# A change to a kernel

A Trainium2 kernel in Tile. Each change is traced through the code before it is run; then its result is given, and at the end why.

## The reference

~~~python
import jax, jax.numpy as jnp
from jax import lax
import numpy as np
D_MODEL = 1024
BATCH = 1
SEQ = 512
DEPTH = 2
N_META = 16
N_A_LAYERS = DEPTH // 2
N_B_LAYERS = DEPTH - N_A_LAYERS
POOL_WINDOWS = (2, 4, 8, 16)
POOL_GROUP = D_MODEL // len(POOL_WINDOWS)
SB_HEADS = 16
SB_HEAD_DIM = D_MODEL // SB_HEADS
Q_BLOCK = 128
PEER_HEADS = 8
PEER_N_KEYS = 128
PEER_N_EXPERTS = PEER_N_KEYS * PEER_N_KEYS
PEER_TOPK = 16
PEER_QUERY_DIM = 256
PEER_HALF = PEER_QUERY_DIM // 2
PEER_CHUNK = 16
EPS = 1e-6
kernel_name = "yoco_pool_stickbreak_peer"
def rmsnorm(x, g):
    xf = x.astype(jnp.float32)
    y = xf * lax.rsqrt(jnp.mean(xf * xf, axis=-1, keepdims=True) + EPS)
    return (y * g.astype(jnp.float32)).astype(x.dtype)
def pool_mixer(h, w_pool, scale):
    L = h.shape[1]
    hf = h.astype(jnp.float32)
    pos = jnp.arange(L)
    outs = []
    for g, w in enumerate(POOL_WINDOWS):
        hg = hf[..., g * POOL_GROUP:(g + 1) * POOL_GROUP]
        c = jnp.cumsum(hg, axis=1)
        c_prev = jnp.pad(c, ((0, 0), (w, 0), (0, 0)))[:, :L]
        cnt = jnp.minimum(pos + 1, w).astype(jnp.float32)[None, :, None]
        pooled = ((c - c_prev) / cnt - hg).astype(h.dtype)
        outs.append(jnp.einsum('bsc,cd->bsd', pooled, w_pool[g]))
    return jnp.concatenate(outs, axis=-1) * scale
def stick_breaking(q, k, v):
    B, L, H, dh = q.shape
    pad = (-L) % Q_BLOCK
    Lp = L + pad
    nblk = Lp // Q_BLOCK
    pw = ((0, 0), (pad, 0), (0, 0), (0, 0))
    qb = jnp.pad(q, pw).reshape(B, nblk, Q_BLOCK, H, dh).transpose(1, 0, 3, 2, 4)
    kp = jnp.pad(k, pw).transpose(0, 2, 1, 3)
    vp = jnp.pad(v, pw).transpose(0, 2, 1, 3)
    key_pos = jnp.arange(Lp)
    key_real = key_pos >= pad
    scale = SB_HEAD_DIM ** -0.5
    def block(args):
        q_blk, i = args
        q_pos = i * Q_BLOCK + jnp.arange(Q_BLOCK)
        z = jnp.einsum('bhqd,bhkd->bhqk', q_blk, kp,
                       preferred_element_type=jnp.float32) * scale
        valid = (key_pos[None, :] < q_pos[:, None]) & key_real[None, :]
        log_keep = jnp.where(valid, jax.nn.log_sigmoid(-z), 0.0)
        after = lax.cumsum(log_keep, axis=3, reverse=True) - log_keep
        log_w = jax.nn.log_sigmoid(z) + after
        wgt = jnp.where(valid, jnp.exp(log_w), 0.0)
        return jnp.einsum('bhqk,bhkd->bqhd', wgt.astype(v.dtype), vp)
    out = lax.map(block, (qb, jnp.arange(nblk)))
    out = out.transpose(1, 0, 2, 3, 4).reshape(B, Lp, H * dh)
    return out[:, pad:]
def peer(h, w_query, sub_keys, u, v):
    B, L, D = h.shape
    nchunk = L // PEER_CHUNK
    hc = h.reshape(B, nchunk, PEER_CHUNK, D).transpose(1, 0, 2, 3)
    def chunk(hx):
        q = jnp.einsum('btd,dq->btq', hx, w_query).reshape(
            B, PEER_CHUNK, PEER_HEADS, 2, PEER_HALF)
        s = jnp.einsum('bthpc,hpnc->bthpn', q, sub_keys,
                       preferred_element_type=jnp.float32)
        top_s, top_i = lax.top_k(s, PEER_TOPK)
        cand_s = (top_s[..., 0, :, None] + top_s[..., 1, None, :]).reshape(
            B, PEER_CHUNK, PEER_HEADS, PEER_TOPK * PEER_TOPK)
        cand_i = (top_i[..., 0, :, None] * PEER_N_KEYS + top_i[..., 1, None, :]).reshape(
            B, PEER_CHUNK, PEER_HEADS, PEER_TOPK * PEER_TOPK)
        best_s, best_pos = lax.top_k(cand_s, PEER_TOPK)
        expert = jnp.take_along_axis(cand_i, best_pos, axis=-1)
        gate = jax.nn.softmax(best_s, axis=-1)
        u_sel = jnp.take(u, expert, axis=0)
        v_sel = jnp.take(v, expert, axis=0)
        act = jax.nn.gelu(jnp.einsum('btd,bthkd->bthk', hx, u_sel,
                                     preferred_element_type=jnp.float32), approximate=False)
        return jnp.einsum('bthk,bthkd->btd', (gate * act).astype(h.dtype), v_sel)
    y = lax.map(chunk, hc)
    return y.transpose(1, 0, 2, 3).reshape(B, L, D)
def setup_inputs(seed: int = 0) -> dict:
    key = jax.random.key(seed)
    ks = jax.random.split(key, 16)
    f = jnp.float32
    D = D_MODEL
    nrm = lambda k, shape, s: jax.random.normal(k, shape, f) * s
    return {
        "x": jax.random.normal(ks[0], (BATCH, SEQ, D), f),
        "meta_tokens": nrm(ks[1], (N_META, D), 1.0),
        "norm_mix": 1.0 + nrm(ks[2], (DEPTH, D), 0.02),
        "norm_ffn": 1.0 + nrm(ks[3], (DEPTH, D), 0.02),
        "pool_w": nrm(ks[4], (N_A_LAYERS, len(POOL_WINDOWS), POOL_GROUP, POOL_GROUP), POOL_GROUP ** -0.5),
        "pool_scale": 0.5 + nrm(ks[5], (N_A_LAYERS, D), 0.05),
        "kv_norm": 1.0 + nrm(ks[6], (D,), 0.02),
        "w_kv": nrm(ks[7], (D, 2 * D), D ** -0.5),
        "k_norm": 1.0 + nrm(ks[8], (SB_HEAD_DIM,), 0.02),
        "w_q": nrm(ks[9], (N_B_LAYERS, D, D), D ** -0.5),
        "q_norm": 1.0 + nrm(ks[10], (N_B_LAYERS, SB_HEAD_DIM), 0.02),
        "w_o": nrm(ks[11], (N_B_LAYERS, D, D), D ** -0.5),
        "peer_wq": nrm(ks[12], (DEPTH, D, PEER_HEADS * PEER_QUERY_DIM), D ** -0.5),
        "peer_keys": nrm(ks[13], (DEPTH, PEER_HEADS, 2, PEER_N_KEYS, PEER_HALF), PEER_HALF ** -0.5),
        "peer_u": nrm(ks[14], (DEPTH, PEER_N_EXPERTS, D), D ** -0.5),
        "peer_v": nrm(ks[15], (DEPTH, PEER_N_EXPERTS, D), 0.25),
    }
def reference(x, meta_tokens, norm_mix, norm_ffn, pool_w, pool_scale, kv_norm, w_kv, k_norm,
              w_q, q_norm, w_o, peer_wq, peer_keys, peer_u, peer_v):
    B = x.shape[0]
    meta = jnp.broadcast_to(meta_tokens[None].astype(x.dtype), (B, N_META, D_MODEL))
    h = jnp.concatenate([meta, x], axis=1)
    L = h.shape[1]
    k_sh = None
    v_sh = None
    for layer in range(DEPTH):
        hn = rmsnorm(h, norm_mix[layer])
        if layer < N_A_LAYERS:
            mix = pool_mixer(hn, pool_w[layer], pool_scale[layer])
        else:
            j = layer - N_A_LAYERS
            q = jnp.einsum('bld,de->ble', hn, w_q[j]).reshape(B, L, SB_HEADS, SB_HEAD_DIM)
            q = rmsnorm(q, q_norm[j])
            mix = jnp.einsum('ble,ed->bld', stick_breaking(q, k_sh, v_sh), w_o[j])
        h = h + mix
        h = h + peer(rmsnorm(h, norm_ffn[layer]), peer_wq[layer], peer_keys[layer],
                     peer_u[layer], peer_v[layer])
        if layer == N_A_LAYERS - 1:
            kv = jnp.einsum('bld,de->ble', rmsnorm(h, kv_norm), w_kv)
            k_sh = rmsnorm(kv[..., :D_MODEL].reshape(B, L, SB_HEADS, SB_HEAD_DIM), k_norm)
            v_sh = kv[..., D_MODEL:].reshape(B, L, SB_HEADS, SB_HEAD_DIM)
    return h[:, N_META:]
_drawn_inputs = setup_inputs
def setup_inputs(seed=0):
    import zlib
    import numpy as np
    out = dict(_drawn_inputs(seed))
    spreads = {}
    factors = {'norm_mix': 2.785, 'kv_norm': 3.449, 'k_norm': 6.424, 'q_norm': 6.15}
    for name, (base, spread) in spreads.items():
        noise = np.random.default_rng([zlib.crc32(name.encode()), seed]).standard_normal(out[name].shape)
        drawn = base * np.exp(spread * noise) if base else spread * noise
        out[name] = __import__('jax').numpy.asarray(drawn.astype(out[name].dtype))
    for name, factor in factors.items():
        out[name] = (out[name] * factor).astype(out[name].dtype)
    return out
~~~

## The kernel

This version passes the check below. Parts that the changes do not touch are left out, as marked.

~~~python
from contextlib import ExitStack
import concourse.bass as bass
import concourse.tile as tile
from concourse import mybir
from concourse._compat import with_exitstack
from concourse.masks import make_identity
F32 = mybir.dt.float32
F32R = mybir.dt.float32r
F16 = mybir.dt.float16
BF = mybir.dt.bfloat16
I32 = mybir.dt.int32
U32 = mybir.dt.uint32
AF = mybir.ActivationFunctionType
ALU = mybir.AluOpType
AX = mybir.AxisListType
PSUM = bass.MemoryType.PSUM
DRAM = bass.MemoryType.DRAM
P = 128
D = 1024
KC = D // P
S = 512
NT = S // P
NM = 16
H = 8
# ... lines 25 to 27 left out
AH = 16
DH = 64
EPS = 1e-6
LOWEST = -3.0e38
GSCALE = 32768.0
# ... lines 33 to 41 left out
@with_exitstack
def trunk_kernel(ctx: ExitStack, tc: tile.TileContext, x, meta, norm_mix, norm_ffn, pool_w, pool_scale,
                 kv_norm, w_kv, k_norm, w_q, q_norm, w_o, peer_wq, peer_keys, peer_ut, peer_uv, out):
    nc = tc.nc
    v, sc, pe, gp, sy = nc.vector, nc.scalar, nc.tensor, nc.gpsimd, nc.sync
    cp = ctx.enter_context(tc.tile_pool(name="cp", bufs=1))
    dram = ctx.enter_context(tc.tile_pool(name="dram", bufs=1, space=DRAM))
    def const(shape, dt, name):
        return cp.tile(shape, dt, name=name)
    ident = const([P, P], F32, "ident")
    make_identity(nc, ident)
    iota_f = const([P, P], F32, "iota_f")
    gp.iota(iota_f, pattern=[[1, P]], base=0, channel_multiplier=0, allow_small_or_imprecise_dtypes=True)
    iota_x = const([P, P, TG], F16, "iota_x")
    v.tensor_copy(iota_x, iota_f.unsqueeze(2).to_broadcast([P, P, TG]))
    iota_b = const([P, TK], BF, "iota_b")
    v.tensor_copy(iota_b, iota_f[:, :TK])
    mhalf = const([P, 8], F32, "mhalf")
    gp.memset(mhalf, -0.5)
    hx = [const([P, D], F32, f"hx{i}") for i in range(NT)]
    hm = const([P, D], F32, "hm")
    for i in range(NT):
        sy.dma_start(hx[i], x[0, i * P:(i + 1) * P, :])
    sy.dma_start(hm, meta)
    def bcast_row(pool, row, name, **kw):
        n = row.shape[-1]
# ... lines 68 to 95 stand in the diff
                kk = 4 * b + k
                pe.transpose(pt[:, k, :], xn[:, kk * P:(kk + 1) * P], ident)
            hs = hi[:, 4 * b:4 * b + 4, i * P:(i + 1) * P]
            sc.activation(hs, pt, AF.Copy)
            v.tensor_sub(lo[:, 4 * b:4 * b + 4, i * P:(i + 1) * P], pt, hs.bitcast(F32))
    def transposed_meta(psp, xn, dst):
        pt = psp.tile([P, 4, P], F32, name="pt", bufs=2)
        pm = pt.rearrange("p a b -> p (a b)")[:, :KC * NM].rearrange("p (k t) -> p k t", k=KC)
        for k in range(KC):
            pe.transpose(pm[:, k, :], xn[:NM, k * P:(k + 1) * P], ident[:NM, :NM])
        v.tensor_copy(dst, pm)
    def mm3(ps, whi, wlo, xhi, xlo, kc):
        for k in range(kc):
            pe.matmul(ps, whi(k), xhi(k), start=k == 0, stop=False)
            pe.matmul(ps, whi(k), xlo(k), start=False, stop=False)
# ... lines 111 to 177 stand in the diff
        nd = len(dense)
        c0 = len(gathered) * P
        ND = nd * P
        NB = ND // TB
        gout = dram.tile([P, NB, NK, TB], F32, name=f"gout{layer}")
        aout = [dram.tile([P, ND], F32, name=f"aout{layer}_{j}") for j in range(NK)]
        with ExitStack() as cl:
            kp = cl.enter_context(tc.tile_pool(name="kp", bufs=1))
            hn_nat = {}
            hi = kp.tile([P, KC, S], F32R, name="hn_hi")
            lo = kp.tile([P, KC, S], F32R, name="hn_lo")
            xtm = kp.tile([P, KC, NM], F32, name="hn_m") if with_meta else None
            keep = set(gathered) | ({NT} if with_meta else set())
# ... lines 191 to 208 stand in the diff
            psu = cl.enter_context(tc.tile_pool(name="psu", bufs=2, space=PSUM))
            gr = cl.enter_context(tc.tile_pool(name="gr", bufs=1))
            paced, vmark, amark, pmark = [], [], [], []
            def load_w(src):
                w = up.tile([P, KC, P], F32, name="w32", bufs=W32)
                sy.dma_start(w, src)
                whi = up.tile([P, KC, P], F32R, name="w_hi", bufs=2)
                wlo = up.tile([P, KC, P], F32R, name="w_lo", bufs=2)
                amark.append(sc.activation(whi, w, AF.Copy))
                paced.append(gp.tensor_sub(wlo, w, whi.bitcast(F32)))
                return w, whi, wlo
            def u_step(j, spill):
                w, whi, wlo = load_w(peer_ut[layer, j])
                ps = psu.tile([P, S], F32, name="psu")
                pmark.append(mm3(ps[:, :ND], lambda k: whi[:, k, :], lambda k: wlo[:, k, :],
                                 lambda k: hi[:, k, c0:], lambda k: lo[:, k, c0:], KC))
                ac = up.tile([P, ND], F32, name="ac", bufs=4)
                sc.activation(ac, ps[:, :ND], AF.Gelu)
                if spill:
                    sc.dma_start(aout[j], ac)
                return ac
            def gather_rows(i, h, i1, i2, gate, ns, acc, first):
                ef = gr.tile([P, TK], F32, name="ef", bufs=2)
                v.tensor_scalar(ef, i1, float(NK), float(layer * NE), ALU.mult, ALU.add)
                ei = gr.tile([P, TK], I32, name=f"ei{i}_{h}")
                v.tensor_add(ei, ef, i2)
                def fetch(s0):
                    pair = []
                    for q in range(2):
                        row = gr.tile([P, 2 * D], F32, name="row", bufs=4)
# ... lines 239 to 244 left out
                def dot(pair):
                    dots = gr.tile([P, 2], F32, name="dots", bufs=2)
                    for q in range(2):
                        prod = gr.tile([P, D], BF, name="prod")
                        with tc.issue_after(vmark[-1].ins):
                            v.scalar_tensor_tensor(prod, pair[q][:, :D], 1.0, hn_nat[i], ALU.mult, ALU.mult,
                                                   accum_out=dots[:, q:q + 1])
# ... lines 252 to 279 left out
            with ExitStack() as c1:
                tp = c1.enter_context(tc.tile_pool(name="tp", bufs=1))
                ps1 = c1.enter_context(tc.tile_pool(name="ps1", bufs=2, space=PSUM))
# ... lines 283 to 361 left out
                with tc.tile_pool(name="qp", bufs=1) as qp:
# ... lines 363 to 375 left out
                            qt = qp.tile([P, S], F32, name="qt", bufs=3)
# ... lines 377 to 415 left out
                def build_gates(n, i1, i2, gate):
# ... lines 417 to 444 left out
                    for t0 in range(0, P, TG):
# ... lines 446 to 453 left out
                        waiting.append((t0, ab))
# ... lines 455 to 483 left out
            with tc.tile_pool(name="vp", bufs=2) as vp, tc.tile_pool(name="psv", bufs=1, space=PSUM) as psv:
# ... lines 485 to 498 left out
                def v_step(j):
# ... lines 500 to 518 left out
                    whi = vp.tile([P, ND], F32R, name="wt_hi")
                    wlo = vp.tile([P, ND], F32R, name="wt_lo")
                    sc.activation(whi, wt, AF.Copy)
                    vmark.append(v.tensor_sub(wlo, wt, whi.bitcast(F32)))
                    for n in range(nd):
                        ts = slice(n * P, (n + 1) * P)
                        for wp, vq, st, en in ((whi, vhi, j == vs[0], False), (whi, vlo, False, False),
                                               (wlo, vhi, False, j == vs[-1])):
                            for half in range(2):
                                pe.matmul(y[n][half], wp[:, ts], vq[:, half * 512:(half + 1) * 512],
# ... lines 529 to 532 left out
                    else:
                        v_step(j)
                    tu += ucost
                    while tr < tu and row_step():
                        tr += ROW_PERIOD[1] / 4
                while row_step():
                    pass
                for n, i in enumerate(dense):
                    for half in range(2):
                        cs = slice(half * 512, (half + 1) * 512)
                        v.tensor_add(hx[i][:, cs], hx[i][:, cs], y[n][half])
            if with_meta:
                rp = cl.enter_context(tc.tile_pool(name="rp", bufs=1))
                rps = cl.enter_context(tc.tile_pool(name="rps", bufs=1, space=PSUM))
                pi = rp.tile([P, 1], I32, name="pi")
                gp.iota(pi, pattern=[[0, 1]], base=0, channel_multiplier=1)
                pj = rp.tile([P, 1], I32, name="pj")
                v.tensor_scalar(pj, pi, NM - 1, None, ALU.bitwise_and)
                pf = rp.tile([P, 1], F32, name="pf")
                v.tensor_copy(pf, pj)
                rr = rp.tile([P, H, NM], F32, name="rr")
                v.tensor_scalar(rr, iota_f[:, :NM].unsqueeze(1).to_broadcast([P, H, NM]), pf, None,
                                ALU.is_equal)
                for half in range(2):
                    cs = slice(half * 512, (half + 1) * 512)
# ... lines 558 to 605 stand in the diff
            gq = kvp.tile([P, 1], F32, name="gq")
            for t, src in ((gk, k_norm), (gq, q_norm[0])):
                for half in range(2):
# ... lines 609 to 716 stand in the diff
    peer(0, True)
    attention()
    peer(1, False)
    for i in range(NT):
        sy.dma_start(out[0, i * P:(i + 1) * P, :], hx[i])
def kernel(x, meta_tokens, norm_mix, norm_ffn, pool_w, pool_scale, kv_norm, w_kv, k_norm,
           w_q, q_norm, w_o, peer_wq, peer_keys, peer_u, peer_v):
    import numpy as np
    import concourse.bacc as bacc
    from concourse.bass_utils import run_bass_kernel_spmd
    ins = dict(
        x=x,
        meta=np.tile(meta_tokens, (H, 1)),
        norm_mix=norm_mix, norm_ffn=norm_ffn, pool_w=pool_w, pool_scale=pool_scale,
        kv_norm=kv_norm, w_kv=w_kv, k_norm=k_norm, w_q=w_q, q_norm=q_norm, w_o=w_o,
        peer_wq=np.asarray(peer_wq).reshape(2, KC, P, 2 * H, P).transpose(0, 3, 2, 1, 4),
        peer_keys=np.asarray(peer_keys).reshape(2, 2 * H, NK, P).transpose(0, 3, 1, 2),
        peer_ut=np.asarray(peer_u).reshape(2, NK, NK, KC, P).transpose(0, 1, 4, 3, 2),
        peer_uv=np.concatenate([peer_u, peer_v], axis=2).reshape(2 * NE, 2 * D),
    )
    nc = bacc.Bacc("TRN2", target_bir_lowering=False, num_devices=1)
    arrays, args = {}, []
    for name, a in ins.items():
        a = np.ascontiguousarray(a)
        arrays[f"in_{name}_dram"] = a
        args.append(nc.dram_tensor(f"in_{name}_dram", a.shape, mybir.dt.from_np(a.dtype),
                                   kind="ExternalInput").ap())
    out = nc.dram_tensor("out_0_dram", (1, S, D), F32, kind="ExternalOutput").ap()
# ... lines 745 to 748 left out
~~~

## The check

Each version is built for the chip and then run in the instruction-level simulator with its race detector on. The run must end, and the outputs must be finite and agree with the reference within bounds. A version can fail by a data race, a semaphore race, a deadlock, NaN or inf, wrong values, a read of memory that it has not written, or a refusal by the build. The simulator fills memory that was never written with NaN and refuses most reads of bytes that still belong to an earlier tile. Tile gives a tile its slot at its first write; tiles of one tag take their slots in the order in which the code first writes them, while other ready work may be reordered; a deadlock over slots is found when the kernel is built.

## Change 1, to the kernel above

~~~diff
--- before.py
+++ after.py
@@ -68,28 +68,15 @@
         t = pool.tile([P, n], F32, name=name, **kw)
         sy.dma_start(t, bass.AP(tensor=row.tensor, offset=row.offset, ap=[[0, P], [1, n]]))
         return t
-    def rstd_of(pool, tiles):
-        ss = pool.tile([P, 8], F32, name="ss")
+    def rstd_of(pool, t):
         junk = pool.tile([P, D], BF, name="junk")
-        for i, t in enumerate(tiles):
-            sc.activation(junk, t, AF.Square, accum_out=ss[:, i:i + 1])
-        n = len(tiles)
-        va = pool.tile([P, 8], F32, name="va")
-        gp.tensor_scalar(va[:, :n], ss[:, :n], 1.0 / D, EPS, ALU.mult, ALU.add)
-        r = pool.tile([P, 8], F32, name="rstd")
-        gp.tensor_tensor(r[:, :n], va[:, :n], mhalf[:, :n], ALU.pow)
+        ss = pool.tile([P, 2], F32, name="ss")
+        sc.activation(junk, t, AF.Square, accum_out=ss[:, 0:1])
+        gp.tensor_scalar(ss[:, 1:2], ss[:, 0:1], 1.0 / D, EPS, ALU.mult, ALU.add)
+        r = pool.tile([P, 1], F32, name="rstd")
+        gp.tensor_tensor(r, ss[:, 1:2], mhalf[:, :1], ALU.pow)
         return r
-    def normed(pool, t, r, i, g, **kw):
-        o = pool.tile([P, D], F32, name="xn", **kw)
-        v.scalar_tensor_tensor(o, t, r[:, i:i + 1], g, ALU.mult, ALU.mult)
-        return o
-    def split(pool, src, shape, name, lo_eng=None, bufs=None):
-        hi = pool.tile(shape, F32R, name=name + "_hi", bufs=bufs)
-        lo = pool.tile(shape, F32R, name=name + "_lo", bufs=bufs)
-        sc.activation(hi, src, AF.Copy)
-        (lo_eng or v).tensor_sub(lo, src, hi.bitcast(F32))
-        return hi, lo
-    def transposed_split(pool, psp, xn, hi, lo, i):
+    def transposed_split(psp, xn, hi, lo, i):
         for b in range(2):
             pt = psp.tile([P, 4, P], F32, name="pt", bufs=2)
             for k in range(4):
@@ -111,67 +98,74 @@
             last = pe.matmul(ps, wlo(k), xhi(k), start=False, stop=k == kc - 1)
         return last
     def pool_mixer():
-        with tc.tile_pool(name="pm", bufs=1) as sp, tc.tile_pool(name="pmps", bufs=2, space=PSUM) as psp:
-            g = bcast_row(sp, norm_mix[0], "gmix")
-            scale = bcast_row(sp, pool_scale[0], "pscale")
-            pw = sp.tile([P, 4, 2, 256], F32, name="pw")
+        with tc.tile_pool(name="pm", bufs=1) as s1, tc.tile_pool(name="pm2", bufs=2) as sp, \
+                tc.tile_pool(name="pmps", bufs=2, space=PSUM) as psp:
+            g = bcast_row(s1, norm_mix[0], "gmix")
+            scale = bcast_row(s1, pool_scale[0], "pscale")
+            pw = s1.tile([P, 4, 2, 256], F32, name="pw")
             sy.dma_start(pw, pool_w[0].rearrange("g (c p) d -> p g c d", p=P))
             L = S + NM
-            xt = sp.tile([P, KC, L], F32, name="xt")
-            tiles = hx + [hm]
-            r = rstd_of(sp, tiles)
-            for i in range(NT):
-                xn = normed(sp, hx[i], r, i, g, bufs=2)
+            rc = s1.tile([P, 4, NM], F32, name="rc")
+            for gi in range(4):
+                w = 2 << gi
+                for t in range(w):
+                    gp.memset(rc[:, gi, t:t + 1], 1.0 / min(t + 1, w))
+            sums = [s1.tile([P, KC, L], F32, name=f"sum{gi}") for gi in range(5)]
+            pooled = s1.tile([P, KC, L], F32, name="pooled")
+            rep = s1.tile([P, KC, H, NM], F32, name="rep")
+            def normed_t(t, n, cols):
+                r = rstd_of(sp, t)
+                xn = sp.tile([P, D], F32, name="xn")
+                v.scalar_tensor_tensor(xn, t, r, g, ALU.mult, ALU.mult)
                 for b in range(2):
                     pt = psp.tile([P, 4, P], F32, name="pt")
                     for k in range(4):
                         kk = 4 * b + k
-                        pe.transpose(pt[:, k, :], xn[:, kk * P:(kk + 1) * P], ident)
-                    sc.activation(xt[:, 4 * b:4 * b + 4, NM + i * P:NM + (i + 1) * P], pt, AF.Copy)
-            xnm = normed(sp, hm, r, NT, g, bufs=2)
-            transposed_meta(psp, xnm, xt[:, :, :NM])
-            rc = sp.tile([P, 4, NM], F32, name="rc")
-            for gi in range(4):
-                w = 2 << gi
-                for t in range(w):
-                    gp.memset(rc[:, gi, t:t + 1], 1.0 / min(t + 1, w))
-            src = xt
-            bufs2 = [sp.tile([P, KC, L], F32, name="wa"), sp.tile([P, KC, L], F32, name="wb")]
-            pt_ = sp.tile([P, KC, L], F32, name="pooled")
-            for gi in range(4):
-                w = 2 << gi
-                h = w // 2
-                dst = bufs2[gi % 2]
-                k0 = 2 * gi
-                v.tensor_copy(dst[:, k0:, :h], src[:, k0:, :h])
-                v.tensor_add(dst[:, k0:, h:], src[:, k0:, h:], src[:, k0:, :L - h])
-                ks = slice(k0, k0 + 2)
-                t0 = sp.tile([P, 2, NM], F32, name="t0")
-                v.tensor_tensor(t0[:, :, :w], dst[:, ks, :w],
-                                rc[:, gi, :w].unsqueeze(1).to_broadcast([P, 2, w]), ALU.mult)
-                v.tensor_sub(pt_[:, ks, :w], t0[:, :, :w], xt[:, ks, :w])
-                v.scalar_tensor_tensor(pt_[:, ks, w:], dst[:, ks, w:], 1.0 / w, xt[:, ks, w:],
-                                       ALU.mult, ALU.subtract)
-                src = dst
-            pm_rep = sp.tile([P, KC, H, NM], F32, name="pmrep")
-            v.tensor_copy(pm_rep, pt_[:, :, :NM].unsqueeze(2).to_broadcast([P, KC, H, NM]))
-            for i in range(NT + 1):
+                        pe.transpose(pt[:, k, :n], xn[:n, kk * P:(kk + 1) * P], ident[:n, :n])
+                    sc.activation(sums[0][:, 4 * b:4 * b + 4, cols], pt[:, :, :n], AF.Copy)
+            def pool_cols(a, b):
+                for gi in range(4):
+                    w = 2 << gi
+                    h = w // 2
+                    src, dst = sums[gi], sums[gi + 1]
+                    k0 = 2 * gi
+                    ks = slice(k0, k0 + 2)
+                    if a == 0:
+                        v.tensor_copy(dst[:, k0:, :h], src[:, k0:, :h])
+                        v.tensor_add(dst[:, k0:, h:b], src[:, k0:, h:b], src[:, k0:, :b - h])
+                        t0 = sp.tile([P, 2, NM], F32, name="t0")
+                        v.tensor_tensor(t0[:, :, :w], dst[:, ks, :w],
+                                        rc[:, gi, :w].unsqueeze(1).to_broadcast([P, 2, w]), ALU.mult)
+                        v.tensor_sub(pooled[:, ks, :w], t0[:, :, :w], sums[0][:, ks, :w])
+                        if b > w:
+                            v.scalar_tensor_tensor(pooled[:, ks, w:b], dst[:, ks, w:b], 1.0 / w,
+                                                   sums[0][:, ks, w:b], ALU.mult, ALU.subtract)
+                    else:
+                        v.tensor_add(dst[:, k0:, a:b], src[:, k0:, a:b], src[:, k0:, a - h:b - h])
+                        v.scalar_tensor_tensor(pooled[:, ks, a:b], dst[:, ks, a:b], 1.0 / w,
+                                               sums[0][:, ks, a:b], ALU.mult, ALU.subtract)
+            def mix(t, lhsT):
                 for half in range(2):
                     ps = psp.tile([P, 512], F32, name="pmix")
                     for gg in range(2):
                         gi = 2 * half + gg
                         for c in range(2):
-                            if i < NT:
-                                lhsT = pt_[:, 2 * gi + c, NM + i * P:NM + (i + 1) * P]
-                            else:
-                                lhsT = pm_rep[:, 2 * gi + c].rearrange("p g t -> p (g t)")
-                            pe.matmul(ps[:, gg * 256:(gg + 1) * 256], lhsT, pw[:, gi, c, :],
+                            pe.matmul(ps[:, gg * 256:(gg + 1) * 256], lhsT(2 * gi + c), pw[:, gi, c, :],
                                       start=c == 0, stop=c == 1)
                     cs = slice(half * 512, (half + 1) * 512)
-                    mx = sp.tile([P, 512], F32, name="mx", bufs=2)
+                    mx = sp.tile([P, 512], F32, name="mx")
                     v.tensor_mul(mx, ps, scale[:, cs])
-                    t = hx[i] if i < NT else hm
                     gp.tensor_add(t[:, cs], t[:, cs], mx)
+            normed_t(hm, NM, slice(0, NM))
+            pool_cols(0, NM)
+            v.tensor_copy(rep, pooled[:, :, :NM].unsqueeze(2).to_broadcast([P, KC, H, NM]))
+            for i in range(NT):
+                cols = slice(NM + i * P, NM + (i + 1) * P)
+                normed_t(hx[i], P, cols)
+                pool_cols(cols.start, cols.stop)
+                mix(hx[i], lambda k: pooled[:, k, cols])
+                if i == 0:
+                    mix(hm, lambda k: rep[:, k].rearrange("p g t -> p (g t)"))
     def peer(layer, with_meta):
         gathered = list(GATHERED)
         dense = [i for i in range(NT) if i not in gathered]
@@ -191,18 +185,18 @@
             for i in keep:
                 hn_nat[i] = kp.tile([P, D], F32, name=f"hnat{i}")
             ym = kp.tile([P, D], F32, name="ym") if with_meta else None
-            with tc.tile_pool(name="pn", bufs=1) as sp, tc.tile_pool(name="pnps", bufs=2, space=PSUM) as psp:
-                g = bcast_row(sp, norm_ffn[layer], "gffn")
+            with tc.tile_pool(name="pn", bufs=2) as sp, tc.tile_pool(name="pnps", bufs=2, space=PSUM) as psp:
+                g = bcast_row(sp, norm_ffn[layer], "gffn", bufs=1)
                 tiles = hx + ([hm] if with_meta else [])
-                r = rstd_of(sp, tiles)
                 for i, t in enumerate(tiles):
+                    r = rstd_of(sp, t)
                     if i in keep:
                         xn = hn_nat[i]
                     else:
                         xn = sp.tile([P, D], F32, name="xn", bufs=2)
-                    v.scalar_tensor_tensor(xn, t, r[:, i:i + 1], g, ALU.mult, ALU.mult)
+                    v.scalar_tensor_tensor(xn, t, r, g, ALU.mult, ALU.mult)
                     if i < NT:
-                        transposed_split(sp, psp, xn, hi, lo, i)
+                        transposed_split(psp, xn, hi, lo, i)
                     else:
                         transposed_meta(psp, xn, xtm)
             up = cl.enter_context(tc.tile_pool(name="up", bufs=1))
@@ -558,48 +552,14 @@
                     ps = rps.tile([P, 512], F32, name=f"rps{half}")
                     pe.matmul(ps, rr.rearrange("p g t -> p (g t)"), ym[:, cs], start=True, stop=True)
                     v.tensor_add(hm[:, cs], hm[:, cs], ps)
-    def norm_transposed(sp, psp, gain, hi, lo, metas=None):
-        g = bcast_row(sp, gain, "gkv", bufs=2)
-        tiles = hx + ([hm] if metas is not None else [])
-        r = rstd_of(sp, tiles)
-        for i, t in enumerate(tiles):
-            xn = normed(sp, t, r, i, g, bufs=2)
-            if i < NT:
-                transposed_split(sp, psp, xn, hi, lo, i)
-            else:
-                pt = psp.tile([P, 4, P], F32, name="pt", bufs=2)
-                pm = pt.rearrange("p a b -> p (a b)")[:, :KC * NM].rearrange("p (k t) -> p k t", k=KC)
-                for k in range(KC):
-                    pe.transpose(pm[:, k, :], xn[:NM, k * P:(k + 1) * P], ident[:NM, :NM])
-                sc.activation(metas[0], pm, AF.Copy)
-                v.tensor_sub(metas[1], pm, metas[0].bitcast(F32))
-    def load_half(sp, src):
-        w = sp.tile([P, KC, 512], F32, name="wn32", bufs=2)
-        sy.dma_start(w, src.rearrange("(k p) n -> p k n", p=P))
-        whi = sp.tile([P, KC, 512], F32R, name="wn_hi", bufs=1)
-        wlo = sp.tile([P, KC, 512], F32R, name="wn_lo", bufs=1)
-        sc.activation(whi, w, AF.Copy)
-        v.tensor_sub(wlo, w, whi.bitcast(F32))
-        return whi, wlo
-    def head_normed(sp, psp, ps, n, dstT, half, gcol, cols):
-        sq = sp.tile([P, 512], F32, name="sq", bufs=2)
-        sc.activation(sq[:n], ps[:n], AF.Square)
-        ss = sp.tile([P, 8], F32, name="hss", bufs=2)
-        v.tensor_reduce(ss[:n], sq[:n].rearrange("p (h c) -> p h c", c=DH), AX.X, ALU.add)
-        gp.tensor_scalar(ss[:n], ss[:n], 1.0 / DH, EPS, ALU.mult, ALU.add)
-        rs = sp.tile([P, 8], F32, name="hrs", bufs=2)
-        gp.tensor_tensor(rs[:n], ss[:n], mhalf[:n], ALU.pow)
-        kn = sp.tile([P, 512], F32, name="kn", bufs=2)
-        v.tensor_tensor(kn[:n].rearrange("p (h c) -> p h c", c=DH), ps[:n].rearrange("p (h c) -> p h c", c=DH),
-                        rs[:n].unsqueeze(2).to_broadcast([n, 8, DH]), ALU.mult)
-        pt = psp.tile([P, 4, P], F32, name="pt", bufs=2)
-        for q in range(4):
-            pe.transpose(pt[:, q, :n], kn[:n, q * P:(q + 1) * P], ident[:n, :n])
-        return sc.activation(dstT[:, 4 * half:4 * half + 4, cols], pt[:, :, :n], AF.Copy, scale=gcol)
+    CW = 256
+    HC = CW // DH
     def attention():
         with ExitStack() as ca:
             kvp = ca.enter_context(tc.tile_pool(name="kvp", bufs=1))
-            kt = kvp.tile([P, KC, NM + S], F32, name="kt")
+            kz = kvp.tile([P, KC, 2, S], F32, name="kz")
+            gp.memset(kz, 0.0)
+            kzm = kvp.tile([P, KC, P], F32, name="kzm")
             qt = kvp.tile([P, KC, S], F32, name="qt")
             vv = [kvp.tile([P, D], F32, name=f"vv{i}") for i in range(NT + 1)]
             gk = kvp.tile([P, 1], F32, name="gk")
@@ -609,108 +569,195 @@
                     sy.dma_start(t[half * DH:(half + 1) * DH, :],
                                  bass.AP(tensor=src.tensor, offset=src.offset, ap=[[1, DH], [1, 1]]))
             v.tensor_scalar(gq, gq, DH ** -0.5, None, ALU.mult)
-            with tc.tile_pool(name="kvw", bufs=1) as sp, tc.tile_pool(name="kvps", bufs=2, space=PSUM) as psp:
-                for which in ("kv", "q"):
-                    hi = sp.tile([P, KC, S], F32R, name="n_hi")
-                    lo = sp.tile([P, KC, S], F32R, name="n_lo")
-                    metas = None
-                    if which == "kv":
-                        metas = (sp.tile([P, KC, NM], F32R, name="m_hi"), sp.tile([P, KC, NM], F32R, name="m_lo"))
-                    norm_transposed(sp, psp, kv_norm if which == "kv" else norm_mix[1], hi, lo, metas)
-                    for quarter in range(4 if which == "kv" else 2):
-                        src = w_kv if which == "kv" else w_q[0]
-                        whi, wlo = load_half(sp, src[:, quarter * 512:(quarter + 1) * 512])
-                        for i in range(NT + (which == "kv")):
-                            n = P if i < NT else NM
-                            ps = psp.tile([P, 512], F32, name="pp", bufs=3)
-                            if i < NT:
-                                xh = lambda k: hi[:, k, i * P:(i + 1) * P]
-                                xl = lambda k: lo[:, k, i * P:(i + 1) * P]
-                            else:
-                                xh = lambda k: metas[0][:, k, :]
-                                xl = lambda k: metas[1][:, k, :]
-                            mm3(ps[:n], xh, xl, lambda k: whi[:, k, :], lambda k: wlo[:, k, :], KC)
-                            if which == "q":
-                                last = head_normed(sp, psp, ps, n, qt, quarter, gq, slice(i * P, (i + 1) * P))
-                            elif quarter < 2:
-                                cols = slice(NM + i * P, NM + (i + 1) * P) if i < NT else slice(0, NM)
-                                head_normed(sp, psp, ps, n, kt, quarter, gk, cols)
-                            else:
-                                sc.activation(vv[i][:n, (quarter - 2) * 512:(quarter - 1) * 512], ps[:n], AF.Copy)
+            own = kvp.tile([P, AH], F32, name="own")
+            pi = kvp.tile([P, 1], I32, name="pi")
+            gp.iota(pi, pattern=[[0, 1]], base=0, channel_multiplier=1)
+            pj = kvp.tile([P, 1], I32, name="pj")
+            v.tensor_scalar(pj, pi, 4, None, ALU.logical_shift_right)
+            pf = kvp.tile([P, 1], F32, name="pf")
+            v.tensor_copy(pf, pj)
+            for g in range(2):
+                v.tensor_scalar(own[:, 8 * g:8 * g + 8], iota_f[:, :8], pf, None, ALU.is_equal)
+            with tc.tile_pool(name="kvw", bufs=2) as sp, tc.tile_pool(name="kvc", bufs=1) as s1, \
+                    tc.tile_pool(name="kvps", bufs=4, space=PSUM) as psp:
+                gkv = s1.tile([P, KC], F32, name="gkv")
+                gmx = s1.tile([P, KC], F32, name="gmx")
+                for t, src in ((gkv, kv_norm), (gmx, norm_mix[1])):
+                    sy.dma_start(t, bass.AP(tensor=src.tensor, offset=src.offset, ap=[[1, P], [P, KC]]))
+                hi = s1.tile([P, KC, S + P], F32R, name="n_hi")
+                lo = s1.tile([P, KC, S + P], F32R, name="n_lo")
+                for i, t in enumerate(hx + [hm]):
+                    r = rstd_of(sp, t)
+                    xn = sp.tile([P, D], F32, name="xn")
+                    v.tensor_scalar(xn, t, r, None, ALU.mult)
+                    transposed_split(psp, xn, hi, lo, i)
+                def load_chunk(src, c, g):
+                    w = sp.tile([P, KC, CW], F32, name="wn32")
+                    sy.dma_start(w, src[:, c * CW:(c + 1) * CW].rearrange("(k p) n -> p k n", p=P))
+                    whi = sp.tile([P, KC, CW], F32R, name="wn_hi")
+                    wlo = sp.tile([P, KC, CW], F32R, name="wn_lo")
+                    for k in range(KC):
+                        sc.activation(whi[:, k], w[:, k], AF.Copy, scale=g[:, k:k + 1])
+                        v.scalar_tensor_tensor(wlo[:, k], w[:, k], g[:, k:k + 1], whi[:, k].bitcast(F32),
+                                               ALU.mult, ALU.subtract)
+                    return whi, wlo
+                def project(i, w):
+                    ps = psp.tile([P, CW], F32, name="pp")
+                    cols = slice(i * P, (i + 1) * P)
+                    mm3(ps, lambda k: hi[:, k, cols], lambda k: lo[:, k, cols],
+                        lambda k: w[0][:, k, :], lambda k: w[1][:, k, :], KC)
+                    return ps
+                def head_normed(i, c, ps, which):
+                    sq = sp.tile([P, CW], F32, name="sq")
+                    sc.activation(sq, ps, AF.Square)
+                    ss = sp.tile([P, 8], F32, name="hss")
+                    v.tensor_reduce(ss[:, :HC], sq.rearrange("p (h c) -> p h c", c=DH), AX.X, ALU.add)
+                    gp.tensor_scalar(ss[:, :HC], ss[:, :HC], 1.0 / DH, EPS, ALU.mult, ALU.add)
+                    rs = sp.tile([P, 8], F32, name="hrs")
+                    gp.tensor_tensor(rs[:, :HC], ss[:, :HC], mhalf[:, :HC], ALU.pow)
+                    if which == "k" and i == NT:
+                        gp.tensor_mul(rs[:, :HC], rs[:, :HC], own[:, c * HC:(c + 1) * HC])
+                    kn = sp.tile([P, CW], F32, name="kn")
+                    v.tensor_tensor(kn.rearrange("p (h c) -> p h c", c=DH), ps.rearrange("p (h c) -> p h c", c=DH),
+                                    rs[:, :HC].unsqueeze(2).to_broadcast([P, HC, DH]), ALU.mult)
+                    pt = psp.tile([P, 4, P], F32, name="pt", bufs=2)
+                    for q in range(2):
+                        pe.transpose(pt[:, q, :], kn[:, q * P:(q + 1) * P], ident)
+                    prs = slice(2 * c, 2 * c + 2)
+                    cols = slice(i * P, (i + 1) * P)
+                    if which == "q":
+                        return sc.activation(qt[:, prs, cols], pt[:, :2], AF.Copy, scale=gq)
+                    if i == NT:
+                        return sc.activation(kzm[:, prs, :], pt[:, :2], AF.Copy, scale=gk)
+                    v.tensor_scalar(kz[DH:, prs, 1, cols], pt[DH:, :2], gk[DH:], None, ALU.mult)
+                    return sc.activation(kz[:DH, prs, 0, cols], pt[:DH, :2], AF.Copy, scale=gk[:DH])
+                for c in range(D // CW):
+                    for which, src, base, g, n in (("k", w_kv, 0, gkv, NT + 1), ("q", w_q[0], 0, gmx, NT)):
+                        w = load_chunk(src, c, g)
+                        for i in range(n):
+                            head_normed(i, c, project(i, w), which)
+                for c in range(D // CW):
+                    w = load_chunk(w_kv, D // CW + c, gkv)
+                    cs = slice(c * CW, (c + 1) * CW)
+                    for i in range(NT + 1):
+                        ps = project(i, w)
+                        if i < NT:
+                            last = sc.activation(vv[i][:, cs], ps, AF.Copy)
+                        else:
+                            v.tensor_tensor(vv[i][:, cs].rearrange("p (h c) -> p h c", c=DH),
+                                            ps.rearrange("p (h c) -> p h c", c=DH),
+                                            own[:, c * HC:(c + 1) * HC].unsqueeze(2).to_broadcast([P, HC, DH]),
+                                            ALU.mult)
             op = ca.enter_context(tc.tile_pool(name="op", bufs=1))
             ohi = op.tile([P, KC, S], F32R, name="o_hi")
             olo = op.tile([P, KC, S], F32R, name="o_lo")
-            with tc.tile_pool(name="at", bufs=2) as sp, tc.tile_pool(name="atc", bufs=1) as sc1, \
-                    tc.tile_pool(name="atps", bufs=5, space=PSUM) as psz, \
-                    tc.tile_pool(name="atpo", bufs=2, space=PSUM) as pso:
-                ntri = sc1.tile([P, P], F32, name="ntri")
+            with tc.tile_pool(name="at", bufs=3) as sp, tc.tile_pool(name="atc", bufs=1) as s1, \
+                    tc.tile_pool(name="atps", bufs=4, space=PSUM) as psz, \
+                    tc.tile_pool(name="atpo", bufs=2, space=PSUM) as pso, \
+                    tc.tile_pool(name="atpm", bufs=1, space=PSUM) as psm:
+                ntri = s1.tile([P, P], F32, name="ntri")
                 gp.memset(ntri, -1.0)
                 gp.affine_select(out=ntri, in_=ntri, pattern=[[-1, P]], compare_op=ALU.is_ge, fill=0.0,
                                  base=0, channel_multiplier=1)
-                nones = sc1.tile([P, P], F32, name="nones")
+                nones = s1.tile([P, P], F32, name="nones")
                 gp.memset(nones, -1.0)
-                negm = sc1.tile([P, P], F32, name="negm")
-                gp.memset(negm, 0.0)
-                gp.affine_select(out=negm, in_=negm, pattern=[[1, P]], compare_op=ALU.is_ge, fill=-1.0e30,
-                                 base=-1, channel_multiplier=-1)
+                ntrim = s1.tile([P, P], F32, name="ntrim")
+                v.tensor_tensor(ntrim.rearrange("p (h t) -> p h t", t=NM), ntri.rearrange("p (h t) -> p h t", t=NM),
+                                own[:, :8].unsqueeze(2).to_broadcast([P, 8, NM]), ALU.mult)
+                nsel = s1.tile([P, 8, 8, NM], F32, name="nsel")
+                gp.memset(nsel, 0.0)
+                for h in range(8):
+                    gp.memset(nsel[:, h, h, :], -1.0)
                 with tc.issue_after(last.ins):
                     tables = sc.preload_act_table_set("natural_log_exp_and_others")
+                def soft(z, wd):
+                    r = sp.tile([P, 512], F32, name="r")[:, :wd]
+                    e = sp.tile([P, 512], F32, name="e")[:, :wd]
+                    spl = sp.tile([P, 512], F32, name="spl", bufs=4)[:, :wd]
+                    v.tensor_scalar(r, z, 0.0, None, ALU.max)
+                    v.scalar_tensor_tensor(e, r, -2.0, z, ALU.mult, ALU.add)
+                    sc.activation(e, e, AF.Exp)
+                    sc.activation(e, e, AF.Ln, bias=1.0)
+                    gp.tensor_add(spl, r, e)
+                    return spl
+                def diagonal(t):
+                    gp.affine_select(out=t[:, :P], in_=t[:, :P], pattern=[[1, P]], compare_op=ALU.is_ge,
+                                     fill=0.0, base=-1, channel_multiplier=-1)
+                def more(out, lhsT, rhs):
+                    pe.matmul(out, lhsT, rhs, start=False, stop=True, skip_group_check=True)
                 with tc.issue_after(tables.ins):
-                    for hd in range(AH):
-                        pr, base = hd // 2, DH * (hd % 2)
-                        hs = slice(base, base + DH)
-                        ws = {}
-                        run = None
-                        for kb in range(NT - 1, -2, -1):
-                            n = P if kb >= 0 else NM
-                            q0 = max(kb, 0) * P
-                            wd = S - q0
-                            kcols = slice(NM + kb * P, NM + (kb + 1) * P) if kb >= 0 else slice(0, NM)
-                            zt = psz.tile([P, 512], F32, name="z")
-                            z = zt[:n, :wd]
-                            pe.matmul(z, kt[hs, pr, kcols], qt[hs, pr, q0:], start=True, stop=True)
-                            e = sp.tile([P, 512], F32, name="e")[:n, :wd]
-                            spl = sp.tile([P, 512], F32, name="spl")[:n, :wd]
-                            sc.activation(e, z, AF.Abs)
-                            sc.activation(e, e, AF.Exp, scale=-1.0)
-                            sc.activation(e, e, AF.Ln, bias=1.0)
-                            v.scalar_tensor_tensor(spl, z, 0.0, e, ALU.max, ALU.add)
-                            if kb >= 0:
-                                gp.affine_select(out=spl[:, :P], in_=spl[:, :P], pattern=[[1, P]],
-                                                 compare_op=ALU.is_ge, fill=0.0, base=-1, channel_multiplier=-1)
-                            pe.matmul(z, ntri[:n, :n], spl, start=False, stop=True, skip_group_check=True)
-                            if run is not None:
-                                o = P if kb >= 0 else 0
-                                pe.matmul(zt[:n, o:wd], nones[:, :n], run, start=False, stop=True,
-                                          skip_group_check=True)
-                            if kb >= 0:
-                                pe.matmul(zt[:, :P], ident, negm, start=False, stop=True, skip_group_check=True)
-                            wg = sp.tile([P, 512], F32, name=f"wg{kb}")[:n, :wd]
-                            sc.activation(wg, z, AF.Exp)
-                            ws[kb] = (wg, q0, n)
-                            if kb == NT - 1:
-                                run = spl
-                            elif kb >= 0:
-                                nr = sp.tile([P, 512], F32, name="run")[:, :wd]
-                                gp.tensor_copy(nr[:, :P], spl[:, :P])
-                                gp.tensor_add(nr[:, P:], spl[:, P:], run)
-                                run = nr
-                        if hd % 2 == 0:
-                            po = pso.tile([P, 512], F32, name="po")
-                        for kb in range(-1, NT):
-                            wg, q0, n = ws[kb]
-                            pe.matmul(po[hs, q0:], vv[kb if kb >= 0 else NT][:n, hd * DH:(hd + 1) * DH], wg,
-                                      start=kb < 0, stop=kb == NT - 1, skip_group_check=True)
-                        if hd % 2 == 1:
-                            sc.activation(ohi[:, pr, :], po, AF.Copy)
-                            v.tensor_sub(olo[:, pr, :], po, ohi[:, pr, :].bitcast(F32))
-            with tc.tile_pool(name="wo", bufs=1) as sp, tc.tile_pool(name="wops", bufs=2, space=PSUM) as psp:
-                for half in range(2):
-                    cs = slice(half * 512, (half + 1) * 512)
-                    whi, wlo = load_half(sp, w_o[0][:, cs])
+                    for g in range(2):
+                        zm = psm.tile([P, S], F32, name="zm")
+                        for q in range(4):
+                            pe.matmul(zm, kzm[:, 4 * g + q, :], qt[:, 4 * g + q, :], start=q == 0, stop=q == 3)
+                        accs = []
+                        for q in range(4):
+                            pr = 4 * g + q
+                            ws = [{}, {}]
+                            runs = [None, None]
+                            for kb in range(NT - 1, -1, -1):
+                                q0 = kb * P
+                                wd = S - q0
+                                for a in range(2):
+                                    zt = psz.tile([P, S], F32, name="z")
+                                    z = zt[:, :wd]
+                                    pe.matmul(z, kz[:, pr, a, q0:q0 + P], qt[:, pr, q0:], start=True, stop=True)
+                                    spl = soft(z, wd)
+                                    diagonal(spl)
+                                    more(z, ntri, spl)
+                                    run = runs[a]
+                                    if run is None:
+                                        runs[a] = spl
+                                    else:
+                                        more(zt[:, P:wd], nones, run)
+                                        nr = sp.tile([P, S], F32, name=f"run{a}", bufs=2)[:, :wd]
+                                        gp.tensor_copy(nr[:, :P], spl[:, :P])
+                                        gp.tensor_add(nr[:, P:], spl[:, P:], run)
+                                        runs[a] = nr
+                                    wg = sp.tile([P, wd], F32, name=f"wg{a}_{kb}", bufs=2)
+                                    sc.activation(wg, z, AF.Exp)
+                                    diagonal(wg)
+                                    ws[a][kb] = wg
+                            if q == 0:
+                                splm = soft(zm, S)
+                                more(zm, ntrim, splm)
+                            for a in range(2):
+                                more(zm, nsel[:, 2 * q + a].rearrange("p h t -> p (h t)"), runs[a])
+                            po = pso.tile([P, S], F32, name="po")
+                            for kb in range(NT):
+                                for a in range(2):
+                                    hd = 2 * pr + a
+                                    pe.matmul(po[a * DH:(a + 1) * DH, kb * P:], vv[kb][:, hd * DH:(hd + 1) * DH],
+                                              ws[a][kb], start=kb == 0, stop=kb == NT - 1, skip_group_check=True)
+                            acc = sp.tile([P, S], F32, name="acc", bufs=5)
+                            sc.activation(acc, po, AF.Copy)
+                            accs.append(acc)
+                        wm = sp.tile([P, S], F32, name="wm", bufs=1)
+                        sc.activation(wm, zm, AF.Exp)
+                        for q in range(4):
+                            pr = 4 * g + q
+                            po = pso.tile([P, S], F32, name="po")
+                            for a in range(2):
+                                hd = 2 * pr + a
+                                pe.matmul(po[a * DH:(a + 1) * DH, :], vv[NT][:, hd * DH:(hd + 1) * DH], wm,
+                                          start=True, stop=True)
+                            v.tensor_add(accs[q], accs[q], po)
+                            sc.activation(ohi[:, pr, :], accs[q], AF.Copy)
+                            gp.tensor_sub(olo[:, pr, :], accs[q], ohi[:, pr, :].bitcast(F32))
+            with tc.tile_pool(name="wo", bufs=2) as sp, tc.tile_pool(name="wops", bufs=4, space=PSUM) as psp:
+                for c in range(D // CW):
+                    cs = slice(c * CW, (c + 1) * CW)
+                    w = sp.tile([P, KC, CW], F32, name="wo32")
+                    sy.dma_start(w, w_o[0][:, cs].rearrange("(k p) n -> p k n", p=P))
+                    whi = sp.tile([P, KC, CW], F32R, name="wo_hi")
+                    wlo = sp.tile([P, KC, CW], F32R, name="wo_lo")
+                    for k in range(0, KC, 4):
+                        sc.activation(whi[:, k:k + 4], w[:, k:k + 4], AF.Copy)
+                        v.tensor_sub(wlo[:, k:k + 4], w[:, k:k + 4], whi[:, k:k + 4].bitcast(F32))
                     for i in range(NT):
-                        ps = psp.tile([P, 512], F32, name="pp", bufs=3)
-                        mm3(ps, lambda k: ohi[:, k, i * P:(i + 1) * P], lambda k: olo[:, k, i * P:(i + 1) * P],
+                        cols = slice(i * P, (i + 1) * P)
+                        ps = psp.tile([P, CW], F32, name="pp")
+                        mm3(ps, lambda k: ohi[:, k, cols], lambda k: olo[:, k, cols],
                             lambda k: whi[:, k, :], lambda k: wlo[:, k, :], KC)
                         v.tensor_add(hx[i][:, cs], hx[i][:, cs], ps)
     pool_mixer()
~~~

### Trace

1. Hunks in order.
   - `rstd_of` takes one tile; `ss` is [P,2]. `normed` and `split` go; `transposed_split` loses its pool argument.
   - `pool_mixer`: five `sums` buffers, column-wise pooling, `rep`; PSUM tags `pt` and `pmix`, two slots each.
   - `peer`: per-tile `rstd_of`, pool `pn` at bufs 2.
   - Attention buffers: `kt` becomes `kz` [P,8,2,512] with zero halves, plus `kzm` and `own`; the meta keys become 128 rows.
   - Projections: `n_hi`/`n_lo` widen to 640 columns, weights come in 256-column chunks, and gains fold into the weights.
   - Softmax part: `negm` goes; `soft`, `diagonal`, `ntrim`, `nsel`, `zm`, `acc`, `wm` come. PSUM is 4+2+1 banks.
   - `w_o`: 256-column chunks, 4 PSUM slots.

2. `rstd_of`: Square writes `ss[:, 0:1]`, gp writes `ss[:, 1:2]`, and the pow reads column 1. Every read byte has a writer. `r` is [P,1], which fits its use as a scalar operand.

3. Does column-wise pooling read columns not yet made? The first call is `pool_cols(0, 16)`. For gi=3, h=8 and w=16: `dst[:,6:,:8]` is copied and 8:16 added, while `b > w` is false, so the t0 path fills all 16 pooled columns. Next is (16,144): gi=0 reads 15:143 and gi=3 reads 8:136, all written. The last is (400,528), where gi=3 reads 392:520. Each `sums[gi+1]` holds channel blocks from 2*gi up, and the next stage needs 2*(gi+1) up. Closed.

4. Is a hidden row altered before its norm? `normed_t(hm...)` precedes `mix(hm...)`, and each `hx[i]` is normed before its own mix. `rep` is filled after `pool_cols(0, NM)` and read at i=0. Closed.

5. Peer: the scalar is now `r`, `g` has bufs=1, and `transposed_split(psp, xn, hi, lo, i)` matches the new signature. Printed code has no remaining call of `normed` or `split`; the unprinted lines cannot be judged.

6. Meta rows. `hm` has 128 rows, meta repeated eight times, so i=4 fills columns 512:640 of a 640-wide tile. `pj` is p>>4, and `own[p,hd]` is 1 where hd%8 = p>>4. For c=3, heads 12:16 are used, inside 16. `kzm` thus keeps row (h,t) only for heads h and h+8, and `zm` sums four pairs to give each head its own 16 rows. `ntrim` keeps the triangle inside each head block; `nsel[:,2q+a]` sends the total of `runs[a]` to block 2q+a. `vv[NT]` is masked by `own`. The algebra agrees.

7. `kz`: memset zeroes everything, then ScalarE writes partitions 0:64 of slot 0 and VectorE 64:128 of slot 1. The 128-row product therefore sees one head. Both read `pt` in PSUM; Tile serializes a same-bank pair.

8. Space in the projection phase: kvp is about 73,952 bytes, kvc 41,024, and kvw 2*32,896 = 65,792, so 180,768. The former phase sums to about 179.7 thousand bytes, so growth is near 1 KiB. `TG` is left out, so the total with `iota_x` cannot be formed. PSUM is `pp` 4 plus `pt` 2, six banks; attention uses seven.

9. Slots over the head loop. `spl` has four: at kb=3 two are held as runs, kb=2 takes a third and fourth, and the first two are released by the `nones` product and the add. `run{a}` has two, the old one being read before the next rotation. `acc` has five with four live; the second acc of g=1 waits for g=0's final copies, which are earlier. `zm` has one: g=1's first matmul waits for `wm` of g=0, whose inputs are all issued before. No cycle appears.

10. PSUM accumulation. `z` begins with start=True, then `more` adds. In `po`, the halves a=0 and a=1 are different quadrants, so each start clears only its own bits, as the Trainium skill's PSUM page puts it (the bank times the quadrants written). At kb=0 each half covers all 512 columns. `zm` is read by `soft` before the first `more` into it, a tracked dependency. Closed.

11. `soft`: r = max(z,0), e = -2r+z = -|z|, so Exp stays at most 1, and r+ln(1+e) is softplus. It is finite for any finite z. Each instruction has at most one PSUM tensor input.

12. What replaces `negm`? The old code added -1e30 to invalid diagonal positions before `sc.activation(wg, z, AF.Exp)`. The new code runs Exp first and then `diagonal(wg)`, which puts 0 where q is not above k. How large is the unmasked argument? For k at or past q in the diagonal block, `diagonal(spl)` has zeroed every spl[j,q] with j>=q, so `ntri` adds 0 at those k. The `nones` product touches only `zt[:, P:wd]`, not the first 128 columns. The argument is therefore the raw score.

13. Size of the raw score. Normalised heads have rms 1 over 64 dims, with gains about 6.15 and 6.424 and scale 1/8. The spread is about 8*6.15*6.424/8 = 39.5, with a worst case near 316. fp32 Exp overflows past about 88.7, some 2.25 spreads out, roughly one percent of entries. Each diagonal block has 8,256 invalid entries, times 4 blocks and 16 heads: thousands of overflows on any schedule. At kb=3 of the first pair, the first trip, about a hundred are already expected.

14. Does the select remove them? `affine_select` picks the fill by position, so stored `wg` is 0 there and the value matmul would see finite numbers. The infinity nevertheless stands in `wg` as the Exp output and is then an input to the GpSimd select. Valid entries have arguments at most 0, up to rounding, and `wm` likewise. So inf appears on the way, not necessarily in the output.

15. Output projection: whi and wlo are filled in two halves of four k each before mm3 reads k 0..7; hx columns are added per chunk. Closed.

16. Weighing: data flow, slots, accumulation and masks hold in the printed lines. The one certain event on every schedule is the overflowing Exp on masked diagonal scores, which the deleted `negm` product used to prevent. The forecast is a non-finite value met at the first `wg`; the doubt is whether an intermediate infinity that the select discards is refused.

Verdict before the run: it produces NaN or inf (chance of passing: 30 in 100).

### Result

The version produced NaN or inf.

~~~text
NonfiniteError: dt.float32@z_16356_set:[[512, 128], [1, 128]]_acted has 88 nonfinite elements, 0.537109375%
~~~

## Trying a fix

Steps 12 to 14 found this fault: the pattern [[512, 128], [1, 128]] on z is the first diagonal block, at kb=3, and 88 nonfinite elements are 0.537109375% of 16,384. A repair must bound masked arguments before Exp; clamping there spares the deleted product.

~~~diff
--- before.py
+++ after.py
@@ -715,4 +715,5 @@
                                         gp.tensor_add(nr[:, P:], spl[:, P:], run)
                                         runs[a] = nr
+                                    v.tensor_scalar(z[:, :P], z[:, :P], 0.0, None, ALU.min)
                                     wg = sp.tile([P, wd], F32, name=f"wg{a}_{kb}", bufs=2)
                                     sc.activation(wg, z, AF.Exp)
~~~

Valid exponents are log weights, at most 0 apart from rounding, so the clamp leaves them alone, while masked ones give at most exp(0)=1 before diagonal(wg) writes 0. Later columns are all valid. The clamp takes no new tile, writes fp32 into PSUM, and no product follows it on that block. Tile orders it against TensorE and ScalarE. What remains is a second fault that this stop hid, in the meta part or the output projection. Chance of passing: 87 in 100.

The patched version passed the check.

The pass confirms that bounding the diagonal block before Exp cures the fault, with the outputs still within bounds; the patched version was not run on a chip. It gives up a direct path from the last TensorE product to Exp: a VectorE pass over `z[:, :P]` now stands between them. `diagonal(wg)` is still needed, since a clamped position gives a finite weight up to 1. The meta path has no masked score, so `wm` needs no such line.

## Why change 1 failed

The deciding rule comes from the message: an infinity in the result of an activation counts, even where a later select writes over it. Before the change, the product of `ident` and `negm` put -1e30 on the masked diagonal scores ahead of Exp, so their exponential was 0.

On a chip the select would likely discard the infinity, since it replaces by position and the matmul reads `wg` only afterwards; this was not run.

The trace in hindsight. The forecast was right. Steps 12 and 13 decided it: step 13's "about a hundred" at kb=3 of the first pair compares with the 88 reported. Recounted, 128*129/2 is 8,256 and 8*6.15*6.424/8 is 39.5.

One number is off: step 8's "about 179.7 thousand" for the former phase is 53,824 + 126,176 = 180,000 bytes, so growth is 768 bytes, which leaves its conclusion intact. Step 8 could not close the total because `TG` is left out, and step 5 left unprinted lines unjudged.

The doubt in steps 14 and 16, whether an infinity that the select discards is refused, is settled: it is. The patched version's pass shows that the space fits and that no second fault stood behind this one in the check.

To carry over. When a mask moves from before an Exp to after it, bound the unmasked argument at the masked positions against fp32 overflow near 88.7, because this check rejects an infinity in the Exp's result even where a later select drops it.
